# A change to a kernel

A Trainium2 kernel in Tile for eight cores. Each change is traced through the code before it is run; then its result is given, and at the end why.

## The inputs

From the reference program:

~~~python
D_MODEL = 1024
BATCH = 1
SEQ = 1024
DEPTH = 1
POOL_GROUPS = 4
POOL_WINDOWS = (2, 4, 8, 16)
POOL_GROUP_W = 128
POOL_W = POOL_GROUPS * POOL_GROUP_W
POOL_OUT_GROUP_W = D_MODEL // POOL_GROUPS
ATTN_HEADS = 16
HEAD_DIM = 64
ATTN_W = ATTN_HEADS * HEAD_DIM
Q_BLOCK = 128
N_BRANCH = 2
IN_W = POOL_W + 3 * ATTN_W + ATTN_HEADS + N_BRANCH * D_MODEL
PEER_HEADS = 8
N_KEYS = 128
N_EXPERTS = N_KEYS * N_KEYS
PEER_HALF = 128
PEER_KEY_DIM = 2 * PEER_HALF
PEER_TOPK = 16
TOK_CHUNK = 128
N_MOD = 6
EPS = 1e-6
NEG_INF = -1e30
kernel_name = "hybrid_pool_fox_peer_adaln_block"
_drawn_inputs = setup_float32
def setup_float32(seed: int = 0) -> dict:
    key = jax.random.key(0)
    ks = jax.random.split(key, 20)
    nrm = jax.random.normal
    d = D_MODEL
    x = nrm(ks[0], (BATCH, SEQ, d), jnp.float32)
    c = nrm(ks[1], (BATCH, d), jnp.float32)
    w_mod = nrm(ks[2], (DEPTH, d, N_MOD * d), jnp.float32) * (0.5 * d ** -0.5)
    b_mod = nrm(ks[3], (DEPTH, N_MOD * d), jnp.float32) * 0.02
    norm1_g = 1.0 + 0.02 * nrm(ks[4], (DEPTH, d), jnp.float32)
    w_in = nrm(ks[5], (DEPTH, d, IN_W), jnp.float32) * d ** -0.5
    b_f = jax.random.uniform(ks[6], (DEPTH, ATTN_HEADS), jnp.float32, 1.0, 4.0)
    w_pool = nrm(ks[7], (DEPTH, POOL_GROUPS, POOL_GROUP_W, POOL_OUT_GROUP_W), jnp.float32) * POOL_GROUP_W ** -0.5
    pool_scale = 1.0 + 0.02 * nrm(ks[8], (DEPTH, d), jnp.float32)
    w_out = nrm(ks[9], (DEPTH, d, d), jnp.float32) * d ** -0.5
    norm2_g = 1.0 + 0.02 * nrm(ks[10], (DEPTH, d), jnp.float32)
    peer_w_query = nrm(ks[11], (DEPTH, d, PEER_HEADS * PEER_KEY_DIM), jnp.float32) * d ** -0.5
    peer_sub_keys = nrm(ks[12], (DEPTH, PEER_HEADS, 2, N_KEYS, PEER_HALF), jnp.float32) * PEER_HALF ** -0.5
    peer_u = nrm(ks[13], (DEPTH, N_EXPERTS, d), jnp.float32) * d ** -0.5
    peer_v = nrm(ks[14], (DEPTH, N_EXPERTS, d), jnp.float32) * PEER_HEADS ** -0.5
    final_g = 1.0 + 0.02 * nrm(ks[15], (d,), jnp.float32)
    return {"x": x, "c": c, "w_mod": w_mod, "b_mod": b_mod, "norm1_g": norm1_g,
            "w_in": w_in, "b_f": b_f, "w_pool": w_pool, "pool_scale": pool_scale,
            "w_out": w_out, "norm2_g": norm2_g, "peer_w_query": peer_w_query,
            "peer_sub_keys": peer_sub_keys, "peer_u": peer_u, "peer_v": peer_v,
            "final_g": final_g}
def setup_float32(seed=0):
    import zlib
    import numpy as np
    out = dict(_drawn_inputs(seed))
    spreads = {}
    factors = {'norm1_g': 5.014, 'pool_scale': 19.243, 'norm2_g': 31.448, 'final_g': 7.76}
    for name, (base, spread) in spreads.items():
        noise = np.random.default_rng([zlib.crc32(name.encode()), seed]).standard_normal(out[name].shape)
        drawn = base * np.exp(spread * noise) if base else spread * noise
        out[name] = __import__('jax').numpy.asarray(drawn.astype(out[name].dtype))
    for name, factor in factors.items():
        out[name] = (out[name] * factor).astype(out[name].dtype)
    return out
def setup_inputs():
    return {k: jnp.asarray(v).astype(jnp.bfloat16) for k, v in setup_float32(0).items()}
~~~

## The kernel

This version passes the check below. Lines that stand in the diff are not repeated here, as marked.

~~~python
import numpy as np
import ml_dtypes
import concourse.bass as bass
from concourse import mybir
from concourse.kernels.custom_comms import mesh
ALL = ("core_a", "core_b", "hbm")
G = [list(range(8))]
F32 = mybir.dt.float32
BF = mybir.dt.bfloat16
U32 = mybir.dt.uint32
AF = mybir.ActivationFunctionType
OP = mybir.AluOpType
AX = mybir.AxisListType
K = 1024
def input_shard_spec():
    return {
        "x": (None, ALL, None),
        "w_mod": (None, None, ALL),
        "b_mod": (None, ALL),
        "b_f": (None, ALL),
        "w_pool": (None, ("core_a", "core_b"), None, "hbm"),
        "pool_scale": (None, ALL),
        "peer_u": (None, ALL, None),
        "peer_v": (None, ALL, None),
    }
def _tables():
    bf = ml_dtypes.bfloat16
    ident = np.eye(128, dtype=np.float32).astype(bf)
# ... lines 29 to 39 stand in the diff
        w = 2 ** (g + 1)
        for j in range(4):
            core[c, :, j] = 1.0 if j <= g else 0.0
# ... lines 43 to 48 stand in the diff
    V, S, P, T, SY = nc.vector, nc.scalar, nc.gpsimd, nc.tensor, nc.sync
    cst_np, core_np = _tables()
    cst_d = nc.inline_tensor(cst_np, name="cst_tab")
    core_d = nc.inline_tensor(core_np, name="core_tab")
    with tc.sbuf_pool(name="arena", bufs=1) as pool, tc.psum_pool(name="ps", bufs=1) as psp:
        def at(off_k, shape, dt, name, bufs=1):
            return pool.tile(shape, dt, name=name, tag=name, offset=int(off_k * K), bufs=bufs)
        misc = [192 * K]
        def keep(shape, dt, name):
            n = int(np.prod(shape[1:])) * mybir.dt.size(dt)
            o = misc[0]
            misc[0] += (n + 31) // 32 * 32
            return pool.tile(shape, dt, name=name, tag=name, offset=o, bufs=1)
        def psa(shape, dt, name):
# ... lines 63 to 78 stand in the diff
        S.dma_start(out=vraw[0:8, :], in_=ins["norm1_g"][0].rearrange("(k p) -> k p", p=128))
        S.dma_start(out=vraw[8:16, :], in_=ins["norm2_g"][0].rearrange("(k p) -> k p", p=128))
# ... lines 81 to 109 stand in the diff
                T.matmul(mps[:, f:f + 1], lhsT=wm[:, k, f * 128:(f + 1) * 128], rhs=cT[:, k:k + 1],
                         start=(k == 0), stop=(k == 7))
        vps = psa([128, 32], BF, "vps")
        T.transpose(vps[:, 0:31], vraw[:], ident[0:31, 0:31])
        vecs = keep([128, 31], F32, "vecs")
        V.tensor_copy(out=vecs[:], in_=vps[:, 0:31])
        msend = keep([128, 6], F32, "msend")
        V.tensor_tensor(out=msend[:], in0=mps[:, 0:6], in1=vecs[:, 25:31], op=OP.add)
        mod = keep([128, 48], F32, "mod")
        mesh.tile_mesh_allgather_device(tc, mod[:].rearrange("p (r f) -> p r f", r=8), msend[:],
                                        "R p f -> S p R f", replica_groups=G)
        sh1, sc1, gt1 = mod[:, 0:8], mod[:, 8:16], mod[:, 16:24]
        sh2, sc2, gt2 = mod[:, 24:32], mod[:, 32:40], mod[:, 40:48]
        g1s = keep([128, 8], F32, "g1s")
        V.scalar_tensor_tensor(out=g1s[:], in0=sc1, scalar=1.0, in1=vecs[:, 0:8], op0=OP.add, op1=OP.mult)
        g2s = keep([128, 8], F32, "g2s")
        V.scalar_tensor_tensor(out=g2s[:], in0=sc2, scalar=1.0, in1=vecs[:, 8:16], op0=OP.add, op1=OP.mult)
        ps05 = keep([128, 1], F32, "ps05")
        V.tensor_scalar(out=ps05[:], in0=vecs[:, 24:25], scalar1=0.5, scalar2=None, op0=OP.mult)
        epsT = keep([128, 1], F32, "epsT")
        V.memset(epsT[:], 1e-6)
        xps = psa([128, 8, 128], BF, "xps")
        for k in range(8):
            T.transpose(xps[:, k, :], xt[:, k * 128:(k + 1) * 128], ident)
        xT = keep([128, 8, 128], BF, "xT")
        V.tensor_copy(out=xT[:], in_=xps[:])
        def rstd_row(src, name, off):
            sq = at(off, [128, 8, 128], BF, name + "sq")
            S.activation(out=sq[:], in_=src, func=AF.Square)
            ssp = psa([128, 128], F32, name + "ss")
            for k in range(8):
                T.matmul(ssp[:], lhsT=ones, rhs=sq[:, k, :], start=(k == 0), stop=(k == 7))
            rr = keep([128, 128], F32, name + "rr")
            S.activation(out=rr[:], in_=ssp[:], func=AF.Sqrt, bias=epsT[:], scale=1.0 / 1024)
            V.reciprocal(out=rr[:], in_=rr[:])
            return rr
        def bc8(r):
            return r.unsqueeze(1).broadcast_to([128, 8, 128])
        rr1 = rstd_row(xT[:], "n1", 64)
# ... lines 149 to 242 stand in the diff
            for a in range(2):
                sps = psb([128, 1024], F32, "sps")
# ... lines 245 to 286 stand in the diff
                T.transpose(tp[:, k, :], ur[:, k * 128:(k + 1) * 128], ident)
            nc.any.tensor_copy(out=UT[:, j], in_=tp[:])
        x1 = keep([128, 8, 128], F32, "x1")
        for mh in range(2):
            t = psa([128, 4, 128], F32, "prj")
            for m in range(4):
                for r in range(8):
                    T.matmul(t[:, m, :], lhsT=wout[:, r, (mh * 4 + m) * 128:(mh * 4 + m + 1) * 128],
                             rhs=yrecv[:, r, :], start=(r == 0), stop=(r == 7))
            for m in range(4):
# ... lines 297 to 321 stand in the diff
            for m in range(4):
# ... lines 323 to 425 stand in the diff
            wrecv.append(wr)
        act = at(112, [128, 16, 2, 8, 64], BF, "act")
        for hf in range(2):
# ... lines 429 to 470 stand in the diff
~~~

## The check

Each version is built for the chip and then run in the instruction-level simulator with its race detector on. The run must end, and the outputs must be finite and agree with the reference within bounds. A version can fail by a data race, a semaphore race, a deadlock, NaN or inf, wrong values, a read of memory that it has not written, or a refusal by the build. The simulator fills memory that was never written with NaN and refuses most reads of bytes that still belong to an earlier tile. Tile gives a tile its slot at its first write; tiles of one tag take their slots in the order in which the code first writes them, while other ready work may be reordered; a deadlock over slots is found when the kernel is built.

## Change 1, to the kernel above

~~~diff
--- before.py
+++ after.py
@@ -29,11 +29,8 @@
     tri = np.where(np.arange(128)[None, :] <= np.arange(128)[:, None], 0.0, -1e30).astype(bf)
     iota = np.broadcast_to(np.arange(128, dtype=np.float32), (128, 128)).astype(bf)
     ones = np.ones((128, 128), dtype=bf)
-    sel = np.zeros((2, 128, 128), dtype=bf)
-    for a in range(2):
-        for s in range(3):
-            sel[a, 32 * s + a, :] = 1
-    cst = np.concatenate([ident, tri, iota, ones, sel[0], sel[1]], axis=1)
+    triu = (np.arange(128)[:, None] <= np.arange(128)[None, :]).astype(np.float32).astype(bf)
+    cst = np.concatenate([ident, tri, iota, ones, triu], axis=1)
     core = np.zeros((8, 128, 24), dtype=np.float32)
     for c in range(8):
         g = c // 2
@@ -43,6 +40,7 @@
         core[c, :, 4] = 1.0 / w
         for p in range(16):
             core[c, :, 5 + p] = 1.0 / min(p + 1, w)
+        core[c, 32, 21] = core[c, 96, 21] = -1.0
     return cst, core
 def kernel(tc, ins, outs):
     nc = tc.nc
@@ -63,16 +61,15 @@
             return psp.tile(shape, dt, name=name, tag="a", bufs=4)
         def psb(shape, dt, name):
             return psp.tile(shape, dt, name=name, tag="b", bufs=2)
-        pid = SY.partition_id()
+        pid = nc.partition_id()
         cT = keep([128, 8], BF, "cT")
         SY.dma_start(out=cT[:], in_=ins["c"][0, :].rearrange("(p k) -> p k", p=128))
         wm = at(48, [128, 8, 768], BF, "wm")
         SY.dma_start(out=wm[:], in_=ins["w_mod"][0].rearrange("(p k) e -> p k e", p=128))
-        cst = keep([128, 768], BF, "cst")
+        cst = keep([128, 640], BF, "cst")
         S.dma_start(out=cst[:], in_=cst_d[:, :])
         ident, tri, iota = cst[:, 0:128], cst[:, 128:256], cst[:, 256:384]
-        ones = cst[:, 384:512]
-        sel = [cst[:, 512:640], cst[:, 640:768]]
+        ones, triu = cst[:, 384:512], cst[:, 512:640]
         xt = at(60, [128, 1024], BF, "xt")
         S.dma_start(out=xt[:], in_=ins["x"][0])
         vraw = at(62, [31, 128], BF, "vraw")
@@ -81,29 +78,18 @@
         S.dma_start(out=vraw[16:24, :], in_=ins["final_g"].rearrange("(k p) -> k p", p=128))
         S.dma_start(out=vraw[24:25, :], in_=ins["pool_scale"][0].rearrange("(k p) -> k p", p=128))
         S.dma_start(out=vraw[25:31, :], in_=ins["b_mod"][0].rearrange("(k p) -> k p", p=128))
+        bfT = keep([128, 2], BF, "bfT")
+        S.dma_start(out=bfT[:], in_=ins["b_f"][0:1, :].broadcast_to([128, 2]))
+        wi = ins["w_in"][0].rearrange("(k p) e -> p k e", p=128)
+        wz = {}
+        wz["v"] = at(112, [128, 8, 130], BF, "wzv")
+        SY.dma_start(out=wz["v"][:, :, 0:128], in_=wi[:, :, bass.ds(pid * 128 + 2560, 128)])
+        SY.dma_start(out=wz["v"][:, :, 128:130], in_=wi[:, :, bass.ds(pid * 2 + 3584, 2)])
+        for n, (nm, base) in enumerate([("q", 512), ("k", 1536)]):
+            wz[nm] = at(114.25 + 2 * n, [128, 8, 128], BF, "wz" + nm)
+            SY.dma_start(out=wz[nm][:], in_=wi[:, :, bass.ds(pid * 128 + base, 128)])
         coreT = keep([128, 24], F32, "coreT")
         SY.dma_start(out=coreT[:], in_=core_d[bass.ds(pid, 1), :, :].rearrange("o p f -> (o p) f"))
-        bfT = keep([2, 1], BF, "bfT")
-        S.dma_start(out=bfT[:], in_=ins["b_f"][0].rearrange("(p o) -> p o", o=1))
-        wfb = at(124, [128, 8, 128], BF, "wfb")
-        P.memset(wfb[:], 0.0)
-        wi = ins["w_in"][0].rearrange("(k p) e -> p k e", p=128)
-        SY.dma_start(out=wfb[:, :, 0:2], in_=wi[:, :, bass.ds(pid * 2 + 3584, 2)])
-        wz = {}
-        for n, (nm, base) in enumerate([("q", 512), ("k", 1536), ("v", 2560), ("u", 0), ("ga", 3600), ("gb", 4624)]):
-            t = at(112 + 2 * n, [128, 8, 128], BF, "wz" + nm)
-            if nm == "u":
-                src = wi[:, :, bass.ds((pid // 2) * 128, 128)]
-            else:
-                src = wi[:, :, bass.ds(pid * 128 + base, 128)]
-            SY.dma_start(out=t[:], in_=src)
-            wz[nm] = t
-        wpool = keep([128, 128], BF, "wpool")
-        S.dma_start(out=wpool[:], in_=ins["w_pool"][0, 0])
-        wout = at(176, [128, 8, 1024], BF, "wout")
-        S.dma_start(out=wout[:], in_=ins["w_out"][0].rearrange("(k p) e -> p k e", p=128))
-        wq = at(80, [128, 8, 2048], BF, "wq")
-        S.dma_start(out=wq[:], in_=ins["peer_w_query"][0].rearrange("(k p) e -> p k e", p=128))
         mps = psa([128, 8], F32, "mps")
         for f in range(6):
             for k in range(8):
@@ -149,94 +135,142 @@
         xn = at(68, [128, 8, 128], F32, "xn")
         V.tensor_tensor(out=xn[:], in0=xT[:], in1=bc8(rr1[:]), op=OP.mult)
         hT = at(66, [128, 8, 128], BF, "hT")
+        last = None
         for k in range(8):
-            e = V if k % 2 else P
-            e.tensor_scalar(out=hT[:, k, :], in0=xn[:, k, :], scalar1=g1s[:, k:k + 1], scalar2=sh1[:, k:k + 1],
-                            op0=OP.mult, op1=OP.add)
-        hA = at(32, [128, 8, 8, 128], BF, "hA")
-        mesh.tile_mesh_allgather_device(tc, hA[:].rearrange("p r k t -> p r (k t)"),
-                                        hT[:].rearrange("p k t -> p (k t)"), "R p f -> S p R f", replica_groups=G)
-        def zmm(w, h, name):
-            t = psa([128, 4, 128], F32, name)
-            for k in range(8):
-                T.matmul(t[:], lhsT=w[:, k, :], rhs=hA[:, 4 * h:4 * h + 4, k, :], start=(k == 0), stop=(k == 7))
+            o, i_ = hT[:, k, :], xn[:, k, :]
+            if k % 3 == 2:
+                last = S.activation(out=o, in_=i_, func=AF.Identity, scale=g1s[:, k:k + 1], bias=sh1[:, k:k + 1])
+            else:
+                V.tensor_scalar(out=o, in0=i_, scalar1=g1s[:, k:k + 1], scalar2=sh1[:, k:k + 1],
+                                op0=OP.mult, op1=OP.add)
+        hA = at(32, [128, 2, 8, 4, 128], BF, "hA")
+        for kh in range(2):
+            mesh.tile_mesh_allgather_device(tc, hA[:, kh].rearrange("p r k t -> p r (k t)"),
+                                            hT[:, 4 * kh:4 * kh + 4].rearrange("p k t -> p (k t)"),
+                                            "R p f -> S p R f", replica_groups=G)
+        wpool = keep([128, 128], BF, "wpool")
+        skr = at(56, [128, 16, 128], BF, "skr")
+        wout = at(176, [128, 8, 1024], BF, "wout")
+        wq = at(80, [128, 8, 2048], BF, "wq")
+        with tc.issue_after(last.ins):
+            for n, (nm, base) in enumerate([("u", 0), ("ga", 3600), ("gb", 4624)]):
+                wz[nm] = at(118.25 + 2 * n, [128, 8, 128], BF, "wz" + nm)
+                if nm == "u":
+                    src = wi[:, :, bass.ds((pid // 2) * 128, 128)]
+                else:
+                    src = wi[:, :, bass.ds(pid * 128 + base, 128)]
+                S.dma_start(out=wz[nm][:], in_=src)
+            S.dma_start(out=wpool[:], in_=ins["w_pool"][0, 0])
+            S.dma_start(out=skr[:], in_=ins["peer_sub_keys"][0].rearrange("h s n c -> n (h s) c"))
+            S.dma_start(out=wout[:], in_=ins["w_out"][0].rearrange("(k p) e -> p k e", p=128))
+            for c4 in range(4):
+                S.dma_start(out=wq[:, 2 * c4:2 * c4 + 2, :],
+                            in_=ins["peer_w_query"][0, c4 * 256:(c4 + 1) * 256, :].rearrange("(k p) e -> p k e", p=128))
+        def zmm(w, hf, name):
+            t = psa([128, 512], F32, name)
+            for k in range(8):
+                T.matmul(t[:], lhsT=w[:, k, 0:128], rhs=hA[:, k // 4, 4 * hf:4 * hf + 4, k % 4, :],
+                         start=(k == 0), stop=(k == 7))
             return t
-        zf = at(72, [2, 1024], F32, "zf")
-        bff = keep([2, 1], F32, "bff")
-        V.tensor_copy(out=bff[:], in_=bfT[:])
-        for h in range(2):
-            t = zmm(wfb, h, "zfp")
-            V.tensor_scalar(out=zf[:, h * 512:(h + 1) * 512], in0=t[0:2].rearrange("p a b -> p (a b)"),
-                            scalar1=bff[:, 0:1], scalar2=None, op0=OP.add)
-        fa = at(76, [2, 1024], F32, "fa")
-        S.activation(out=fa[:], in_=zf[:], func=AF.Abs)
-        S.activation(out=fa[:], in_=fa[:], func=AF.Exp, scale=-1.0)
-        S.activation(out=fa[:], in_=fa[:], func=AF.Ln, bias=1.0)
-        V.scalar_tensor_tensor(out=fa[:], in0=zf[:], scalar=0.0, in1=fa[:], op0=OP.min, op1=OP.subtract)
-        onesf = at(64, [2, 1024], F32, "onesf")
-        P.memset(onesf[:], 1.0)
-        V.tensor_tensor_scan(out=zf[:], data0=onesf[:], data1=fa[:], initial=0.0, op0=OP.mult, op1=OP.subtract)
-        Fs = at(164, [128, 1024], BF, "Fs")
-        P.memset(Fs[:], 0.0)
-        V.tensor_copy(out=Fs[0:2], in_=zf[:])
-        V.tensor_tensor(out=fa[:], in0=zf[:], in1=Fs[0:2], op=OP.subtract)
-        V.tensor_copy(out=Fs[32:34], in_=fa[:])
-        fm = at(64, [2, 1024], BF, "fm")
-        V.tensor_copy(out=fm[:], in_=fa[:])
-        V.tensor_tensor(out=Fs[64:66], in0=fa[:], in1=fm[:], op=OP.subtract)
-        qz = [at(126, [128, 1024], BF, "qz0"), at(128, [128, 1024], BF, "qz1")]
+        def tk(ap, hf):
+            return ap[:, hf * 512:(hf + 1) * 512]
+        qz = [at(124.5, [128, 1024], BF, "qz0"), at(126.5, [128, 1024], BF, "qz1")]
+        kz = [at(128.5, [128, 1024], BF, "kz0"), at(130.5, [128, 1024], BF, "kz1")]
+        vz = [at(132.5, [128, 8, 128], BF, "vz0"), at(134.5, [128, 8, 128], BF, "vz1")]
+        lz = at(162.25, [128, 2, 2, 8, 128], BF, "lz")
+        us = [at(136.5, [128, 1040], F32, "us0"), at(140.75, [128, 1040], F32, "us1"), at(145, [128, 1040], F32, "us2")]
+        P.memset(lz[:], 0.0)
+        P.memset(vz[0][:, :, 64:128], 0.0)
+        P.memset(vz[1][:, :, 0:64], 0.0)
         P.memset(qz[0][64:128], 0.0)
         P.memset(qz[1][0:64], 0.0)
-        kT = at(130, [128, 1024], BF, "kT")
-        for h in range(2):
-            cs = slice(h * 512, (h + 1) * 512)
-            t = zmm(wz["q"], h, "zq").rearrange("p a b -> p (a b)")
-            S.activation(out=qz[0][0:64, cs], in_=t[0:64], func=AF.Copy, scale=0.125)
-            S.activation(out=qz[1][64:128, cs], in_=t[64:128], func=AF.Copy, scale=0.125)
-            t = zmm(wz["k"], h, "zk").rearrange("p a b -> p (a b)")
-            V.tensor_copy(out=kT[:, cs], in_=t)
-        vz = [at(132, [128, 8, 128], BF, "vz0"), at(134, [128, 8, 128], BF, "vz1")]
-        P.memset(vz[0][:, :, 64:128], 0.0)
-        P.memset(vz[1][:, :, 0:64], 0.0)
-        for q4 in range(2):
-            t = psa([128, 4, 128], F32, "zv")
-            for i in range(4):
-                for k in range(8):
-                    T.matmul(t[:, i, :], lhsT=hA[:, q4 * 4 + i, k, :], rhs=wz["v"][:, k, :],
-                             start=(k == 0), stop=(k == 7))
-            V.tensor_copy(out=vz[0][:, q4 * 4:q4 * 4 + 4, 0:64], in_=t[:, :, 0:64])
-            S.copy(out=vz[1][:, q4 * 4:q4 * 4 + 4, 64:128], in_=t[:, :, 64:128])
-        us = [at(144, [128, 1040], F32, "us0"), at(148.25, [128, 1040], F32, "us1"), at(136, [128, 1040], F32, "us2")]
+        P.memset(qz[0][64:65], 1.0)
+        P.memset(qz[0][96:97], 1.0)
+        P.memset(qz[1][0:1], 1.0)
+        P.memset(qz[1][32:33], 1.0)
         for u in us:
             P.memset(u[:, 0:16], 0.0)
-        for h in range(2):
-            t = zmm(wz["u"], h, "zu").rearrange("p a b -> p (a b)")
-            S.copy(out=us[0][:, 16 + h * 512:16 + (h + 1) * 512], in_=t)
-        cur = us[0]
-        for j in range(4):
-            nxt = us[1 + j % 2]
-            sh = 2 ** j
-            V.scalar_tensor_tensor(out=nxt[:, 16:], in0=cur[:, 16 - sh:1040 - sh], scalar=coreT[:, j:j + 1],
-                                   in1=cur[:, 16:], op0=OP.mult, op1=OP.add)
-            cur = nxt
-        pl = at(166, [128, 1024], BF, "pl")
-        V.scalar_tensor_tensor(out=pl[:], in0=cur[:, 16:], scalar=coreT[:, 4:5], in1=us[0][:, 16:],
-                               op0=OP.mult, op1=OP.subtract)
-        p16 = keep([128, 16], F32, "p16")
-        V.tensor_tensor(out=p16[:], in0=cur[:, 16:32], in1=coreT[:, 5:21], op=OP.mult)
-        V.tensor_tensor(out=pl[:, 0:16], in0=p16[:], in1=us[0][:, 16:32], op=OP.subtract)
-        yaG = at(170, [128, 1024], F32, "yaG")
-        tgb = at(140.25, [128, 1024], BF, "tgb")
-        for h in range(2):
-            cs = slice(h * 512, (h + 1) * 512)
-            t = zmm(wz["ga"], h, "zga").rearrange("p a b -> p (a b)")
-            S.activation(out=yaG[:, cs], in_=t, func=AF.Tanh, scale=0.5)
-            t = zmm(wz["gb"], h, "zgb").rearrange("p a b -> p (a b)")
-            S.activation(out=tgb[:, cs], in_=t, func=AF.Tanh, scale=0.5)
-            t2 = psa([128, 512], F32, "yap")
-            T.matmul(t2[:], lhsT=wpool[:], rhs=pl[:, cs], start=True, stop=True)
-            V.scalar_tensor_tensor(out=yaG[:, cs], in0=yaG[:, cs], scalar=1.0, in1=t2[:], op0=OP.add, op1=OP.mult)
-        ysend = at(168, [128, 8, 128], BF, "ysend")
+        for hf in range(2):
+            t = zmm(wz["q"], hf, "zq")
+            S.activation(out=tk(qz[0][0:64], hf), in_=t[0:64], func=AF.Copy, scale=0.125)
+            S.activation(out=tk(qz[1][64:128], hf), in_=t[64:128], func=AF.Copy, scale=0.125)
+            t = zmm(wz["k"], hf, "zk")
+            V.tensor_copy(out=tk(kz[0][0:64], hf), in_=t[0:64])
+            V.tensor_copy(out=tk(kz[1][64:128], hf), in_=t[64:128])
+        zf = keep([128, 8, 2], F32, "zf")
+        for i0, n in ((0, 3), (3, 3), (6, 2)):
+            t = psa([128, 3, 130], F32, "zv")
+            for i in range(n):
+                for k in range(8):
+                    T.matmul(t[:, i, :], lhsT=hA[:, k // 4, i0 + i, k % 4, :], rhs=wz["v"][:, k, :],
+                             start=(k == 0), stop=(k == 7))
+            V.tensor_tensor(out=zf[:, i0:i0 + n, :], in0=t[:, 0:n, 128:130],
+                            in1=bfT[:].unsqueeze(1).broadcast_to([128, n, 2]), op=OP.add)
+            V.tensor_copy(out=vz[0][:, i0:i0 + n, 0:64], in_=t[:, 0:n, 0:64])
+            S.copy(out=vz[1][:, i0:i0 + n, 64:128], in_=t[:, 0:n, 64:128])
+        fx = keep([128, 2, 8, 2], F32, "fx")
+        fe = keep([128, 8, 2], F32, "fe")
+        V.tensor_scalar(out=fe[:], in0=zf[:], scalar1=0.0, scalar2=-1.0, op0=OP.abs_max, op1=OP.mult)
+        S.activation(out=fe[:], in_=fe[:], func=AF.Exp)
+        S.activation(out=fe[:], in_=fe[:], func=AF.Ln, bias=1.0)
+        V.tensor_scalar(out=zf[:], in0=zf[:], scalar1=0.0, scalar2=None, op0=OP.min)
+        V.tensor_tensor(out=fx[:, 0], in0=fe[:], in1=zf[:], op=OP.subtract)
+        for a in range(2):
+            V.tensor_tensor_scan(out=fx[:, 1, :, a], data0=ones[:, 0:8], data1=fx[:, 0, :, a], initial=0.0,
+                                 op0=OP.mult, op1=OP.add)
+        V.tensor_tensor(out=fx[:, 1], in0=fx[:, 1], in1=fx[:, 0], op=OP.subtract)
+        fb = keep([128, 2, 2, 8, 2], BF, "fb")
+        V.tensor_copy(out=fb[:, 0], in_=fx[:])
+        V.tensor_tensor(out=fb[:, 1], in0=fx[:], in1=fb[:, 0], op=OP.subtract)
+        for s_ in range(2):
+            for a in range(2):
+                c0 = 64 * (1 - a)
+                for c1 in (c0, c0 + 32):
+                    (V if s_ else P).tensor_copy(out=lz[:, s_, :, :, c1], in_=fb[:, s_, :, :, a])
+        fps = psb([128, 1024], F32, "fps")
+        for i in range(8):
+            for n, (s_, kd) in enumerate(((0, 0), (0, 1), (1, 0), (1, 1))):
+                T.matmul(fps[:, i * 128:(i + 1) * 128], lhsT=lz[:, s_, kd, i, :], rhs=(ones if kd else triu),
+                         start=(n == 0), stop=(n == 3))
+        fhi = at(172, [128, 1024], BF, "fhi")
+        S.copy(out=fhi[:], in_=fps[:])
+        V.scalar_tensor_tensor(out=kz[0][64:128], in0=fhi[64:128], scalar=coreT[64:128, 21:22], in1=fps[64:128],
+                               op0=OP.mult, op1=OP.add)
+        V.scalar_tensor_tensor(out=kz[1][0:64], in0=fhi[0:64], scalar=coreT[0:64, 21:22], in1=fps[0:64],
+                               op0=OP.mult, op1=OP.add)
+        pl = at(48, [128, 1024], BF, "pl")
+        yaG = at(52, [128, 1024], F32, "yaG")
+        tgb = at(149.25, [128, 1024], BF, "tgb")
+        def pooling():
+            for hf in range(2):
+                t = zmm(wz["u"], hf, "zu")
+                S.copy(out=tk(us[0][:, 16:], hf), in_=t[:])
+            cur = us[0]
+            for j in range(4):
+                nxt = us[1 + j % 2]
+                sh = 2 ** j
+                P.scalar_tensor_tensor(out=nxt[:, 16:], in0=cur[:, 16 - sh:1040 - sh], scalar=coreT[:, j:j + 1],
+                                       in1=cur[:, 16:], op0=OP.mult, op1=OP.add)
+                cur = nxt
+            P.scalar_tensor_tensor(out=pl[:], in0=cur[:, 16:], scalar=coreT[:, 4:5], in1=us[0][:, 16:],
+                                   op0=OP.mult, op1=OP.subtract)
+            p16 = keep([128, 16], F32, "p16")
+            P.tensor_tensor(out=p16[:], in0=cur[:, 16:32], in1=coreT[:, 5:21], op=OP.mult)
+            P.tensor_tensor(out=pl[:, 0:16], in0=p16[:], in1=us[0][:, 16:32], op=OP.subtract)
+        def gates():
+            for hf in range(2):
+                t = zmm(wz["ga"], hf, "zga")
+                S.activation(out=tk(yaG[:], hf), in_=t[:], func=AF.Tanh, scale=0.5)
+                t = zmm(wz["gb"], hf, "zgb")
+                S.activation(out=tk(tgb[:], hf), in_=t[:], func=AF.Tanh, scale=0.5)
+            for hf in range(2):
+                cs = slice(hf * 512, (hf + 1) * 512)
+                t2 = psa([128, 512], F32, "yap")
+                T.matmul(t2[:], lhsT=wpool[:], rhs=pl[:, cs], start=True, stop=True)
+                V.scalar_tensor_tensor(out=yaG[:, cs], in0=yaG[:, cs], scalar=1.0, in1=t2[:], op0=OP.add, op1=OP.mult)
+        pooling()
+        gates()
+        ysend = at(50, [128, 8, 128], BF, "ysend")
         for i in range(8):
             L = (i + 1) * 128
             ybp = psa([128, 128], F32, "ybp")
@@ -245,42 +279,38 @@
                 D = L - 128
                 for o in range(0, D, 512):
                     n = min(512, D - o)
-                    T.matmul(sps[:, o:o + n], lhsT=qz[a][:, D:L], rhs=kT[:, o:o + n], start=True, stop=False)
-                    T.matmul(sps[:, o:o + n], lhsT=sel[a], rhs=Fs[:, o:o + n], start=False, stop=True)
-                T.matmul(sps[:, D:L], lhsT=qz[a][:, D:L], rhs=kT[:, D:L], start=True, stop=False)
-                T.matmul(sps[:, D:L], lhsT=sel[a], rhs=Fs[:, D:L], start=False, stop=False)
+                    T.matmul(sps[:, o:o + n], lhsT=qz[a][:, D:L], rhs=kz[a][:, o:o + n], start=True, stop=True)
+                T.matmul(sps[:, D:L], lhsT=qz[a][:, D:L], rhs=kz[a][:, D:L], start=True, stop=False)
                 T.matmul(sps[:, D:L], lhsT=ident, rhs=tri, start=False, stop=True)
                 st = pool.tile([128, 4], F32, name="st", tag="st", offset=(174 * K), bufs=4)
                 V.tensor_reduce(out=st[:, 0:1], in_=sps[:, 0:L], axis=AX.X, op=OP.max, negate=True)
-                p = at(152.5, [128, 1024], BF, "p", bufs=3)
+                p = at(151.25, [128, 1024], BF, "p", bufs=3)
                 S.activation(out=p[:, 0:L], in_=sps[:, 0:L], func=AF.Exp, bias=st[:, 0:1], accum_out=st[:, 1:2])
                 V.reciprocal(out=st[:, 2:3], in_=st[:, 1:2])
                 V.tensor_scalar(out=p[:, 0:L], in0=p[:, 0:L], scalar1=st[:, 2:3], scalar2=0.5, op0=OP.mult, op1=OP.mult)
                 ptp = psa([128, 8, 128], BF, "ptp")
                 for j in range(i + 1):
                     T.transpose(ptp[:, j, :], p[:, j * 128:(j + 1) * 128], ident)
-                pt = at(158.5, [128, 8, 128], BF, "pt", bufs=2)
+                pt = at(157.25, [128, 8, 128], BF, "pt", bufs=2)
                 nc.any.tensor_copy(out=pt[:, 0:i + 1, :], in_=ptp[:, 0:i + 1, :])
                 for j in range(i + 1):
                     T.matmul(ybp[:], lhsT=vz[a][:, j, :], rhs=pt[:, j, :], start=(a == 0 and j == 0),
                              stop=(a == 1 and j == i))
             cs = slice(i * 128, L)
-            yt = at(162.5, [128, 128], F32, "yt", bufs=2)
+            yt = at(161.25, [128, 128], F32, "yt", bufs=2)
             V.scalar_tensor_tensor(out=yt[:], in0=tgb[:, cs], scalar=1.0, in1=ybp[:], op0=OP.add, op1=OP.mult)
             V.scalar_tensor_tensor(out=ysend[:, i, :], in0=yaG[:, cs], scalar=ps05[:], in1=yt[:], op0=OP.mult, op1=OP.add)
         yrecv = keep([128, 8, 128], BF, "yrecv")
         mesh.tile_mesh_alltoall_device(tc, yrecv[:], ysend[:], replica_groups=G)
         UT = at(0, [128, 16, 8, 128], BF, "UT")
-        skr = at(60, [128, 16, 128], BF, "skr")
-        SY.dma_start(out=skr[:], in_=ins["peer_sub_keys"][0].rearrange("h s n c -> n (h s) c"))
-        skT = at(48, [128, 16, 128], BF, "skT")
+        skT = at(60, [128, 16, 128], BF, "skT")
         for b in range(2):
             tp = psa([128, 8, 128], BF, "tp")
             for k in range(8):
                 T.transpose(tp[:, k, :], skr[:, b * 8 + k, :], ident)
             nc.any.tensor_copy(out=skT[:, b * 8:b * 8 + 8, :], in_=tp[:])
         for j in range(16):
-            ur = at(72, [128, 1024], BF, "ur", bufs=4)
+            ur = at(64, [128, 1024], BF, "ur", bufs=8)
             SY.dma_start(out=ur[:], in_=ins["peer_u"][0, j * 128:(j + 1) * 128, :])
             tp = psa([128, 8, 128], BF, "tp")
             for k in range(8):
@@ -297,25 +327,32 @@
                 mm = mh * 4 + m
                 V.scalar_tensor_tensor(out=x1[:, mm, :], in0=t[:, m, :], scalar=gt1[:, mm:mm + 1], in1=xT[:, mm, :],
                                        op0=OP.mult, op1=OP.add)
-        rr2 = rstd_row(x1[:], "n2", 126)
-        xn2 = at(128, [128, 8, 128], F32, "xn2")
+        rr2 = rstd_row(x1[:], "n2", 112)
+        xn2 = at(114, [128, 8, 128], F32, "xn2")
         V.tensor_tensor(out=xn2[:], in0=x1[:], in1=bc8(rr2[:]), op=OP.mult)
-        h2T = keep([128, 8, 128], BF, "h2T")
-        for k in range(8):
-            e = V if k % 2 else P
-            e.tensor_scalar(out=h2T[:, k, :], in0=xn2[:, k, :], scalar1=g2s[:, k:k + 1], scalar2=sh2[:, k:k + 1],
-                            op0=OP.mult, op1=OP.add)
-        hall = at(64, [128, 8, 8, 128], BF, "hall")
-        mesh.tile_mesh_allgather_device(tc, hall[:].rearrange("p r k t -> p r (k t)"),
-                                        h2T[:].rearrange("p k t -> p (k t)"), "R p f -> S p R f", replica_groups=G)
-        qpT = at(52, [128, 16, 128], BF, "qpT")
-        sc = at(32, [128, 16, 128], F32, "sc")
+        h2T = keep([128, 2, 8, 64], BF, "h2T")
+        for hf in range(2):
+            for k in range(8):
+                o, i_ = h2T[:, hf, k, :], xn2[:, k, hf * 64:hf * 64 + 64]
+                if k % 3 == 2:
+                    S.activation(out=o, in_=i_, func=AF.Identity, scale=g2s[:, k:k + 1], bias=sh2[:, k:k + 1])
+                else:
+                    e = P if k == 4 else V
+                    e.tensor_scalar(out=o, in0=i_, scalar1=g2s[:, k:k + 1], scalar2=sh2[:, k:k + 1],
+                                    op0=OP.mult, op1=OP.add)
+        hall = at(64, [128, 2, 8, 8, 64], BF, "hall")
+        for hf in range(2):
+            mesh.tile_mesh_allgather_device(tc, hall[:, hf].rearrange("p r k t -> p r (k t)"),
+                                            h2T[:, hf].rearrange("p k t -> p (k t)"), "R p f -> S p R f",
+                                            replica_groups=G)
+        qpT = at(56, [128, 16, 128], BF, "qpT")
+        sc = at(160, [128, 16, 128], F32, "sc")
         for b in range(4):
             t = psa([128, 4, 128], F32, "qp")
             for m in range(4):
                 hp = b * 4 + m
                 for k in range(8):
-                    T.matmul(t[:, m, :], lhsT=wq[:, k, hp * 128:(hp + 1) * 128], rhs=h2T[:, k, :],
+                    T.matmul(t[:, m, :], lhsT=wq[:, k, hp * 128:(hp + 1) * 128], rhs=h2T[:, :, k, :],
                              start=(k == 0), stop=(k == 7))
             S.copy(out=qpT[:, b * 4:b * 4 + 4, :], in_=t[:])
             t = psa([128, 4, 128], F32, "scp")
@@ -323,103 +360,118 @@
                 hp = b * 4 + m
                 T.matmul(t[:, m, :], lhsT=qpT[:, hp, :], rhs=skT[:, hp, :], start=True, stop=True)
             S.copy(out=sc[:, b * 4:b * 4 + 4, :], in_=t[:])
-        v16 = at(40, [128, 16, 16], F32, "v16")
-        i16 = at(41, [128, 16, 16], U32, "i16")
+        ic16 = keep([128, 16, 16], BF, "ic16")
+        P.tensor_copy(out=ic16[:], in_=iota[:, 0:16].unsqueeze(2).broadcast_to([128, 16, 16]))
+        io8 = at(176, [128, 128, 8], BF, "io8")
+        P.tensor_copy(out=io8[:], in_=iota.unsqueeze(2).broadcast_to([128, 128, 8]))
+        Vt = at(32, [128, 16, 1024], BF, "Vt")
+        for q in range(4):
+            SY.dma_start(out=Vt[:, q * 4:q * 4 + 4, :],
+                         in_=ins["peer_v"][0, q * 512:(q + 1) * 512, :].rearrange("(j p) d -> p j d", p=128))
+        v16 = at(186, [128, 16, 16], F32, "v16")
+        i16 = at(187, [128, 16, 16], U32, "i16")
         NEG = -3.0e38
         for hp in range(16):
-            wk = at(56, [128, 128], F32, "wk", bufs=2)
+            wk = at(168, [128, 128], F32, "wk", bufs=2)
             V.max(out=v16[:, hp, 0:8], in_=sc[:, hp, :])
             V.max_index(out=i16[:, hp, 0:8], in_max=v16[:, hp, 0:8], in_values=sc[:, hp, :])
             V.match_replace(out=wk[:], in_to_replace=v16[:, hp, 0:8], in_values=sc[:, hp, :], imm_value=NEG)
             V.max(out=v16[:, hp, 8:16], in_=wk[:])
             V.max_index(out=i16[:, hp, 8:16], in_max=v16[:, hp, 8:16], in_values=wk[:])
-        ib = at(42, [128, 16, 16], BF, "ib")
+        ib = at(188, [128, 16, 16], BF, "ib")
         V.tensor_copy(out=ib[:], in_=i16[:])
+        ibv = ib[:].rearrange("p (h s) r -> p h s r", s=2)
+        ibx = []
+        for s_ in range(2):
+            t = at(80 + 4 * s_, [128, 8, 16, 16], BF, "ibx%d" % s_)
+            S.copy(out=t[:], in_=ibv[:, :, s_, :].unsqueeze(3).broadcast_to([128, 8, 16, 16]))
+            ibx.append(t)
         vv = v16[:].rearrange("p (h s) r -> p h s r", s=2)
         s1, s2 = vv[:, :, 0, :], vv[:, :, 1, :]
-        cd = at(43, [128, 8, 80], F32, "cd")
+        cd = at(188.5, [128, 8, 80], F32, "cd")
         V.tensor_tensor(out=cd[:, :, 0:64].rearrange("p h (a b) -> p h a b", a=8),
                         in0=s1[:, :, 0:8].unsqueeze(3).broadcast_to([128, 8, 8, 8]),
                         in1=s2[:, :, 0:8].unsqueeze(2).broadcast_to([128, 8, 8, 8]), op=OP.add)
         V.tensor_tensor(out=cd[:, :, 64:72], in0=s1[:, :, 0:1].broadcast_to([128, 8, 8]), in1=s2[:, :, 8:16], op=OP.add)
         V.tensor_tensor(out=cd[:, :, 72:80], in0=s2[:, :, 0:1].broadcast_to([128, 8, 8]), in1=s1[:, :, 8:16], op=OP.add)
-        gv = at(45.5, [128, 8, 16], F32, "gv")
-        gi = at(46, [128, 8, 16], U32, "gi")
+        gv = at(191, [128, 8, 16], F32, "gv")
+        gi = at(191.5, [128, 8, 16], U32, "gi")
         for h in range(8):
-            wk = at(57, [128, 80], F32, "wk2", bufs=2)
+            wk = at(169, [128, 80], F32, "wk2", bufs=2)
             V.max(out=gv[:, h, 0:8], in_=cd[:, h, :])
             V.max_index(out=gi[:, h, 0:8], in_max=gv[:, h, 0:8], in_values=cd[:, h, :])
             V.match_replace(out=wk[:], in_to_replace=gv[:, h, 0:8], in_values=cd[:, h, :], imm_value=NEG)
             V.max(out=gv[:, h, 8:16], in_=wk[:])
             V.max_index(out=gi[:, h, 8:16], in_max=gv[:, h, 8:16], in_values=wk[:])
-        gm = at(46.5, [128, 8, 16], F32, "gm")
+        gm = at(160, [128, 8, 16], F32, "gm")
         V.tensor_tensor(out=gm[:], in0=gv[:], in1=gv[:, :, 0:1].broadcast_to([128, 8, 16]), op=OP.subtract)
         S.activation(out=gm[:], in_=gm[:], func=AF.Exp)
         gs = keep([128, 8], F32, "gs")
         V.tensor_reduce(out=gs[:], in_=gm[:], axis=AX.X, op=OP.add)
         V.reciprocal(out=gs[:], in_=gs[:])
-        gb16 = at(47, [128, 128], BF, "gb16")
+        gb16 = at(166.5, [128, 128], BF, "gb16")
         V.tensor_tensor(out=gb16[:].rearrange("p (h k) -> p h k", h=8), in0=gm[:],
                         in1=gs[:].unsqueeze(2).broadcast_to([128, 8, 16]), op=OP.mult)
         gif = gi[:].rearrange("p h k -> p (h k)")
-        aI = at(47.25, [128, 128], U32, "aI")
+        aI = at(160.5, [128, 128], U32, "aI")
         V.tensor_single_scalar(out=aI[:], in_=gif, scalar=3, op=OP.logical_shift_right)
-        bI = at(56, [128, 128], U32, "bI")
+        bI = at(161, [128, 128], U32, "bI")
         V.tensor_single_scalar(out=bI[:], in_=gif, scalar=7, op=OP.bitwise_and)
-        pos = at(56.5, [128, 128], F32, "pos")
+        pos = at(161.5, [128, 128], F32, "pos")
         V.tensor_copy(out=pos[:], in_=gif)
-        m0 = at(57, [128, 128], F32, "m0")
+        m0 = at(162, [128, 128], F32, "m0")
         V.tensor_scalar(out=m0[:], in0=pos[:], scalar1=64.0, scalar2=None, op0=OP.is_lt)
-        m2 = at(57.5, [128, 128], F32, "m2")
+        m2 = at(162.5, [128, 128], F32, "m2")
         V.tensor_scalar(out=m2[:], in0=pos[:], scalar1=72.0, scalar2=None, op0=OP.is_ge)
-        af = at(58, [128, 128], F32, "af")
+        af = at(163, [128, 128], F32, "af")
         V.tensor_tensor(out=af[:], in0=aI[:], in1=m0[:], op=OP.mult)
-        t1 = at(58.5, [128, 128], F32, "t1")
+        t1 = at(163.5, [128, 128], F32, "t1")
         V.scalar_tensor_tensor(out=t1[:], in0=pos[:], scalar=-64.0, in1=m2[:], op0=OP.add, op1=OP.mult)
-        ab = at(59, [128, 128], BF, "ab")
+        ab = at(164, [128, 128], BF, "ab")
         V.tensor_tensor(out=ab[:], in0=af[:], in1=t1[:], op=OP.add)
-        bf_ = at(59.25, [128, 128], F32, "bf_")
+        bf_ = at(164.25, [128, 128], F32, "bf_")
         V.tensor_tensor(out=bf_[:], in0=bI[:], in1=m0[:], op=OP.mult)
         V.tensor_tensor(out=m0[:], in0=m0[:], in1=m2[:], op=OP.add)
         V.tensor_scalar(out=m0[:], in0=m0[:], scalar1=-1.0, scalar2=1.0, op0=OP.mult, op1=OP.add)
         V.scalar_tensor_tensor(out=t1[:], in0=pos[:], scalar=-56.0, in1=m0[:], op0=OP.add, op1=OP.mult)
-        bb = at(59.75, [128, 128], BF, "bb")
+        bb = at(164.75, [128, 128], BF, "bb")
         V.tensor_tensor(out=bb[:], in0=bf_[:], in1=t1[:], op=OP.add)
-        ibv = ib[:].rearrange("p (h s) r -> p h s r", s=2)
         rank = []
-        for s_, rk, off in ((0, ab, 60), (1, bb, 32)):
-            eq = at(off, [128, 8, 16, 16], BF, "eq%d" % s_)
+        for s_, rk in ((0, ab), (1, bb)):
+            eq = at(168 + 4 * s_, [128, 8, 16, 16], BF, "eq%d" % s_)
             V.tensor_tensor(out=eq[:],
-                            in0=rk[:].rearrange("p (h k) -> p h k", h=8).unsqueeze(3).broadcast_to([128, 8, 16, 16]),
-                            in1=iota[:, 0:16].unsqueeze(1).unsqueeze(1).broadcast_to([128, 8, 16, 16]), op=OP.is_equal)
-            V.tensor_tensor(out=eq[:], in0=eq[:], in1=ibv[:, :, s_, :].unsqueeze(2).broadcast_to([128, 8, 16, 16]),
-                            op=OP.mult)
-            ii = at(36 + 0.5 * s_, [128, 128], F32, "ii%d" % s_)
-            V.tensor_reduce(out=ii[:].rearrange("p (h k) -> p h k", h=8), in_=eq[:], axis=AX.X, op=OP.add)
-            iib = at(37 + 0.25 * s_, [128, 128], BF, "iib%d" % s_)
-            V.tensor_copy(out=iib[:], in_=ii[:])
+                            in0=rk[:].rearrange("p (h k) -> p h k", h=8).unsqueeze(2).broadcast_to([128, 8, 16, 16]),
+                            in1=ic16[:].unsqueeze(1).broadcast_to([128, 8, 16, 16]), op=OP.is_equal)
+            V.tensor_tensor(out=eq[:], in0=eq[:], in1=ibx[s_][:], op=OP.mult)
+            for w in (8, 4, 2):
+                V.tensor_tensor(out=eq[:, :, 0:w, :], in0=eq[:, :, 0:w, :], in1=eq[:, :, w:2 * w, :], op=OP.add)
+            iib = at(166 + 0.25 * s_, [128, 8, 16], BF, "iib%d" % s_)
+            V.tensor_tensor(out=iib[:], in0=eq[:, :, 0, :], in1=eq[:, :, 1, :], op=OP.add)
             rank.append(iib)
         trp = psa([128, 3, 128], BF, "trp")
-        T.transpose(trp[:, 0, :], rank[0][:], ident)
-        T.transpose(trp[:, 1, :], rank[1][:], ident)
+        T.transpose(trp[:, 0, :], rank[0][:].rearrange("p h k -> p (h k)"), ident)
+        T.transpose(trp[:, 1, :], rank[1][:].rearrange("p h k -> p (h k)"), ident)
         T.transpose(trp[:, 2, :], gb16[:], ident)
-        prT = at(38, [128, 3, 128], F32, "prT")
+        prT = keep([128, 3, 128], BF, "prT")
         V.tensor_copy(out=prT[:], in_=trp[:])
         wrecv = []
         for hf in range(2):
             ws = at(144 + 16 * hf, [128, 128, 64], BF, "ws%d" % hf)
-            for t4 in range(16):
-                wp = psa([128, 4, 128], F32, "wp")
-                for q in range(4):
-                    tk = hf * 64 + t4 * 4 + q
-                    o2 = at(48, [128, 128], BF, "o2", bufs=6)
-                    o1 = at(50, [128, 128], BF, "o1", bufs=6)
-                    V.tensor_scalar(out=o2[:], in0=iota, scalar1=prT[:, 1, tk:tk + 1], scalar2=None, op0=OP.is_equal)
-                    V.tensor_scalar(out=o1[:], in0=iota, scalar1=prT[:, 0, tk:tk + 1], scalar2=prT[:, 2, tk:tk + 1],
-                                    op0=OP.is_equal, op1=OP.mult)
-                    T.matmul(wp[:, q, :], lhsT=o2[:], rhs=o1[:], start=True, stop=True)
-                dst = ws[:, :, t4 * 4:t4 * 4 + 4].rearrange("p i t -> p t i")
-                S.copy(out=dst, in_=wp[:])
+            for t8 in range(8):
+                tk0 = hf * 64 + t8 * 8
+                def bc(n):
+                    return prT[:, n, tk0:tk0 + 8].unsqueeze(1).broadcast_to([128, 128, 8])
+                o2 = at(178, [128, 128, 8], BF, "o2", bufs=2)
+                o1 = at(182, [128, 128, 8], BF, "o1", bufs=2)
+                V.tensor_tensor(out=o2[:], in0=io8[:], in1=bc(1), op=OP.is_equal)
+                V.tensor_tensor(out=o1[:], in0=io8[:], in1=bc(0), op=OP.is_equal)
+                V.tensor_tensor(out=o1[:], in0=o1[:], in1=bc(2), op=OP.mult)
+                for q2 in range(2):
+                    wp = psa([128, 4, 128], F32, "wp")
+                    for q in range(4):
+                        T.matmul(wp[:, q, :], lhsT=o2[:, :, q2 * 4 + q], rhs=o1[:, :, q2 * 4 + q], start=True, stop=True)
+                    dst = ws[:, :, t8 * 8 + q2 * 4:t8 * 8 + q2 * 4 + 4].rearrange("p i t -> p t i")
+                    S.copy(out=dst, in_=wp[:])
             wr = at(80 + 16 * hf, [128, 8, 16, 64], BF, "wr%d" % hf)
             mesh.tile_mesh_alltoall_device(tc, wr[:].rearrange("p r j t -> p r (j t)"),
                                            ws[:].rearrange("p (s j) t -> p s (j t)", s=8), replica_groups=G)
@@ -429,42 +481,48 @@
             for j in range(16):
                 t = psb([128, 8, 64], F32, "g1")
                 for k in range(8):
-                    T.matmul(t[:], lhsT=UT[:, j, k, :], rhs=hall[:, :, k, hf * 64:hf * 64 + 64],
+                    T.matmul(t[:], lhsT=UT[:, j, k, :], rhs=hall[:, hf, :, k, :],
                              start=(k == 0), stop=(k == 7))
                 S.activation(out=act[:, j, hf], in_=t[:], func=AF.Gelu)
-        Vt = at(32, [128, 16, 1024], BF, "Vt")
-        for q in range(4):
-            SY.dma_start(out=Vt[:, q * 4:q * 4 + 4, :],
-                         in_=ins["peer_v"][0, q * 512:(q + 1) * 512, :].rearrange("(j p) d -> p j d", p=128))
-        ro = at(30, [128, 2, 8, 64], BF, "ro")
+        fg = vecs[:, 16:24]
+        def bk(ap, n):
+            return ap.unsqueeze(2).broadcast_to([128, 8, n])
         for hf in range(2):
             for j in range(16):
                 V.tensor_tensor(out=act[:, j, hf], in0=act[:, j, hf], in1=wrecv[hf][:, :, j, :], op=OP.mult)
-            rs = at(176 + 8 * hf, [128, 8, 8, 64], BF, "rs%d" % hf)
+        pieces = [(0, 0, 64), (1, 0, 32), (1, 32, 32)]
+        for pi, (hf, o, n) in enumerate(pieces):
+            rs = at((176, 184, 188)[pi], [128, 8, 8, n], BF, "rs%d" % pi)
             for m in range(8):
-                t = psa([128, 8, 64], F32, "g2")
+                t = psa([128, 8, n], F32, "g2")
                 for j in range(16):
-                    T.matmul(t[:], lhsT=Vt[:, j, m * 128:(m + 1) * 128], rhs=act[:, j, hf],
+                    T.matmul(t[:], lhsT=Vt[:, j, m * 128:(m + 1) * 128], rhs=act[:, j, hf, :, o:o + n],
                              start=(j == 0), stop=(j == 15))
                 nc.any.tensor_copy(out=rs[:, :, m, :], in_=t[:])
-            mesh.tile_mesh_reducescatter_device(tc, ro[:, hf].rearrange("p m t -> p (m t)"),
+            ro = at(4 * pi, [128, 8, n], BF, "ro%d" % pi)
+            mesh.tile_mesh_reducescatter_device(tc, ro[:].rearrange("p m t -> p (m t)"),
                                                 rs[:].rearrange("p s m t -> p s (m t)"), "R p S f -> S p f",
                                                 replica_groups=G)
-        x2 = at(0, [128, 8, 128], F32, "x2")
-        for hf in range(2):
+            t0 = hf * 64 + o
+            x2 = at(4 * pi + 1, [128, 8, n], F32, "x2%d" % pi)
+            V.tensor_tensor(out=x2[:], in0=ro[:], in1=bk(gt2, n), op=OP.mult)
+            V.tensor_tensor(out=x2[:], in0=x2[:], in1=x1[:, :, t0:t0 + n], op=OP.add)
+            sq = at(4 * pi + 3, [128, 8, n], BF, "sq%d" % pi)
+            S.activation(out=sq[:], in_=x2[:], func=AF.Square)
+            V.tensor_tensor(out=x2[:], in0=x2[:], in1=bk(fg, n), op=OP.mult)
+            ssp = psa([128, n], F32, "ssf")
+            for k in range(8):
+                T.matmul(ssp[:], lhsT=ones, rhs=sq[:, k, :], start=(k == 0), stop=(k == 7))
+            rr = at(16 + pi, [128, n], F32, "rrf%d" % pi)
+            S.activation(out=rr[:], in_=ssp[:], func=AF.Sqrt, bias=epsT[:], scale=1.0 / 1024)
+            V.reciprocal(out=rr[:], in_=rr[:])
+            ob = at(20 + pi, [128, 8, n], BF, "ob%d" % pi)
+            V.tensor_tensor(out=ob[:], in0=x2[:], in1=rr[:].unsqueeze(1).broadcast_to([128, 8, n]), op=OP.mult)
+            ops_ = psa([64, 8, 128], BF, "ops")
             for m in range(8):
-                V.scalar_tensor_tensor(out=x2[:, m, hf * 64:hf * 64 + 64], in0=ro[:, hf, m, :], scalar=gt2[:, m:m + 1],
-                                       in1=x1[:, m, hf * 64:hf * 64 + 64], op0=OP.mult, op1=OP.add)
-        rr3 = rstd_row(x2[:], "n3", 4)
-        ob = at(6, [128, 8, 128], BF, "ob")
-        for m in range(8):
-            V.scalar_tensor_tensor(out=ob[:, m, :], in0=x2[:, m, :], scalar=vecs[:, 16 + m:17 + m], in1=rr3[:],
-                                   op0=OP.mult, op1=OP.mult)
-        ops_ = psa([128, 8, 128], BF, "ops")
-        for m in range(8):
-            T.transpose(ops_[:, m, :], ob[:, m, :], ident)
-        fo = at(8, [128, 1024], BF, "fo")
-        V.tensor_copy(out=fo[:], in_=ops_[:].rearrange("p m d -> p (m d)"))
-        fa_ = at(10, [128, 8, 1024], BF, "fall")
-        mesh.tile_mesh_allgather_device(tc, fa_[:], fo[:], "R p f -> S p R f", replica_groups=G)
-        SY.dma_start(out=outs[0][0].rearrange("(r p) d -> p r d", p=128), in_=fa_[:])
+                T.transpose(ops_[0:n, m, :], ob[:, m, :], ident)
+            fo = at(24 + 2 * pi, [64, 1024], BF, "fo%d" % pi)
+            V.tensor_copy(out=fo[0:n], in_=ops_[0:n].rearrange("p m d -> p (m d)"))
+            fa_ = at((64, 80, 96)[pi], [64, 8, 1024], BF, "fall%d" % pi)
+            mesh.tile_mesh_allgather_device(tc, fa_[0:n], fo[0:n], "R p f -> S p R f", replica_groups=G)
+            SY.dma_start(out=outs[0][0].rearrange("(r p) d -> p r d", p=128)[t0:t0 + n], in_=fa_[0:n])
~~~

### Trace

1. Hunks in order.
 - Tables: `sel` removed, `triu` added, `cst` 768 to 640 columns, `core[c, 32, 21]` and `core[c, 96, 21]` set to -1.
 - Loads: `pid` for all engines, `bfT` [128, 2], `wzv` [128, 8, 130]; later weights go to the S queue under `issue_after(last.ins)`.
 - Gather: `hA` in two k halves, `zmm` re-indexed.
 - Forget gate: token-major `zf`, `fx`, `fb`, `lz`, `fps` (tag b), rows folded into `qz`/`kz`. Pooling moves to P.
 - Attention: one matmul per score range. `skr`, `skT`, `ur` move.
 - Second half: `h2T`/`hall` token-split; rank lookup and one-hots widened; `prT` BF; `Vt` earlier.
 - Tail: three pieces, each with its own reducescatter, norm, transpose, allgather and store.

2. Tables. `cst` is 5 × 128 = 640 columns, read as 0:128 to 512:640. `coreT` has 24 columns; 21 follows 5 + 15 = 20. No collision.

3. Loads. `wzv` is 2080 B from 112 KiB, ending below 114.25; `q`, `k`, `u`, `ga`, `gb` end at 124.25. The last forget column is 7 · 2 + 3584 + 2 = 3600, the base of `ga`. Both `wzv` parts are written before the `zv` matmuls. `last` is the k = 5 activation, on S, the engine that issues the block. Could `skr` (56 to 60) land on live `wm` (48 to 60)? Its first write waits for `wm`'s release, after the `mps` matmuls, which precede `last` in the data flow. No cycle.

4. Does `keep` overflow above 192 KiB? cT 32, cst 1280, bfT 32, coreT 96, vecs 128, msend 32, mod 192, g1s/g2s/ps05/epsT 128, xT 2048, n1rr 512, wpool 256: 4736. Then zf 64, fx 128, fe 64, fb 128, p16 64: 5184. Then yrecv 2048, x1 4096, n2rr 512, h2T 2048, ic16 512, gs 32, prT 768: 15200. The Trainium skill's SBUF page leaves about 208 KiB usable, so about 16 KiB here; it fits by roughly 1 KiB.

5. Gather and `zmm`. k = 0 reads `hA[:, 0, 4*hf.., 0]`, k = 5 reads `hA[:, 1, .., 1]`, k = 7 reads `hA[:, 1, .., 3]`; each half is filled from `hT[:, 4*kh:4*kh+4]`. Right elements. The output is [128, 512] while rhs is [128, 4, 128]: 512 elements each, in the same order. Whether the builder wants equal ranks is not printed; `qp` has the same form with 128 against 2 × 64. This stays a residual risk.

6. Forget values. `fe` is -|z|, then ln(1 + exp(-|z|)); minus min(z, 0) gives softplus(-z), finite. `zv` covers chunks 0–2, 3–5, 6–7 at 3 · 130 · 4 = 1560 B, inside one bank; the last trip reads only `0:n`. The scan runs over eight chunks with ones; subtracting `fx[:, 0]` makes it exclusive. `fps` for i = 0 adds hi and lo of kd 0 through `triu` and of kd 1 through `ones`: within-chunk prefix plus all earlier chunks. For i = 7, columns 896:1024 stay in the second bank. Each group of four finishes before the next `start`, which the skill's PSUM page allows: bits are cleared, not data.

7. Are all of `lz`, `qz`, `kz` written? `lz` is zeroed, then head 0 goes to columns 64 and 96 and head 1 to columns 0 and 32. `qz[0]` rows 64 and 96 become 1 after their block is zeroed. `kz[0][64:128]` is fully written: row 64 takes 0 · fhi + fps rounded, row 96 takes fps - fhi, since column 21 is -1 at 96. For head 1 the -1 at 32 serves. Other extra rows carry zero times zero. The sign matches the removed scan, which subtracted log-sigmoid. Two BF terms instead of three keep about 16 bits; at a sum near 1300 that is about 0.01 in a logit, below the rounding already in q and k.

8. Operand rules. `kz` updates take one PSUM input on V; `fhi` and its scalar start at the same partition. P reads only SBUF in pooling: `us`, `coreT`, `p16`; `pl` it only writes. The shift reads down to column 16 - 8 = 8 inside the zeroed 0:16. The output tile differs from the source each trip (us0→us1→us2→us1→us2). No operand here breaks a stated rule.

9. Attention space: tgb ends 151.25, p 157.25, pt 161.25, yt 162.25, then lz to 170.25; fhi 172–174, st 174. Nothing live overlaps. In tag a, `ptp` is first written before `ybp`, and `yap` waits only on P and S work that needs no later tag-a tile; no slot cycle.

10. Second half space. `ur` 64–80 with eight slots, then `hall` 64–80. `Vt` 32–64 covers `qpT` and `skT`; its loads wait for the scores, and nothing that the scores need follows them. `io8` 176–178, `o2` to 182, `o1` to 186, v16 to cd to 191, gi to 192. `ibx` 80–88 is replaced by `wr0` after the eq products. `ws1` 160–176 covers scratch such as `iib` and `gb16`, whose last readers are the transposes into `trp`; `prT` is now kept elsewhere. `prT` lies clear of `ws1`.

11. Rank and one-hot. `eq` is [h, r, k]; `ic16` holds r; `ibx` holds the index at r. Adds at w = 8, 4, 2 read disjoint halves, and one term is nonzero, so BF is exact. `o2[i, t]` compares i with `prT[:, 1, tk0 + t]`; q2 = 1, q = 3 uses t = 7 and writes ws column t8·8 + 7. The last is 63. Same product as the per-token form.

12. Tail. Pieces start at tokens 0, 64, 96 with n = 64, 32, 32, covering 128. `x2` is multiplied by `fg` only after `sq` and the residual add; Tile orders that write after read. `ops_[0:n]`, `fo[0:n]`, `fa_[0:n]` are written before use, and unwritten rows 32–63 are never read. `ro`, `x2`, `sq`, `rr`, `ob`, `fo` lie in 0–30, over `UT`, whose readers ended with `g1`. `fall` at 64, 80, 96 follows `hall` and `wr`. Could a remote write arrive on live `UT`? The ready handling is inside the mesh helper, not printed; the helper is given the tile.

13. Weighing. No certain fault was found. The riskiest new access is `kz[a]`'s position rows, closed by the full-block write `kz[0][64:128]` with `coreT[64:128, 21:22]`. What remains is builder acceptance of unequal ranks in matmuls and the helper's treatment of 64- and 32-partition gathers. The forecast is a pass.

Verdict before the run: it passes the check (chance of passing: 74 in 100).

### Result

The version was refused by the build.

~~~text
ValueError: I-493: Engine Pool is invalid for TensorScalarPtr instruction. Must be DVE. A scalar_tensor_tensor runs only on the Vector engine (DVE), and the compiler refuses the program. Use nc.vector.scalar_tensor_tensor
~~~

## Trying a fix

The message refuses a `scalar_tensor_tensor` (instruction `TensorScalarPtr`) on engine Pool: only the Vector engine may issue it. The change moved pooling from `V` to `P` and with it two printed calls. One writes `nxt[:, 16:]` and is traced four times, once per `j`; the other writes `pl[:]`. The message names no line, but both calls are of the refused form, so both need mending. Step 8 checked only that the operands of `P` lie in SBUF, not the opcode. A repair that keeps these calls has to supply an allowed engine, so both calls go to `V` with their operands unchanged. The two `P.tensor_tensor` calls for `p16` and `pl[:, 0:16]` are another operation and stay on `P`. Every other printed `scalar_tensor_tensor` is already on `V`, and the `tensor_scalar` on `P` was in the passing version.

~~~diff
--- before.py
+++ after.py
@@ -250,8 +250,8 @@
                 nxt = us[1 + j % 2]
                 sh = 2 ** j
-                P.scalar_tensor_tensor(out=nxt[:, 16:], in0=cur[:, 16 - sh:1040 - sh], scalar=coreT[:, j:j + 1],
+                V.scalar_tensor_tensor(out=nxt[:, 16:], in0=cur[:, 16 - sh:1040 - sh], scalar=coreT[:, j:j + 1],
                                        in1=cur[:, 16:], op0=OP.mult, op1=OP.add)
                 cur = nxt
-            P.scalar_tensor_tensor(out=pl[:], in0=cur[:, 16:], scalar=coreT[:, 4:5], in1=us[0][:, 16:],
+            V.scalar_tensor_tensor(out=pl[:], in0=cur[:, 16:], scalar=coreT[:, 4:5], in1=us[0][:, 16:],
                                    op0=OP.mult, op1=OP.subtract)
             p16 = keep([128, 16], F32, "p16")
~~~

Five traced instructions move to the engine that had them before, so this refusal cannot return from pooling. Tiles, offsets and arithmetic stay the same; the edges from `V` to the two remaining `P` calls are ordinary tile dependencies, and no tag-a slot order changes. The main risk is a second fault that the early refusal hid: matmul operands of unequal rank, the gathers over 64 or 32 partitions, or the reused arena space. A pass is more likely than not. Chance of passing: 77 in 100.

The patched version stopped with an error in the simulator.

~~~text
concourse.bass_interp.WorkerFailure: Worker process crashed during simulation: 1 (exit code 1), 2 (exit code 1), 3 (exit code 1), 4 (exit code 1), 5 (exit code 1), 6 (exit code 1), 7 (exit code 1), 8 (exit code 1)
Worker 1 raised NotImplementedError: DVE TensorScalarPtr wait:S[DVE_88]>=24 out=[dt.float32@fe_413_set:[[16, 128], [1, 16]]] in=[dt.float32@zf_335_set:[[16, 128], [1, 16]], 0, -1] op0=AluOpType.abs_max reverse0=False op1=AluOpType.mult reverse1=False apply_transpose=False is_tensor_scalar_addr=False is_scalar_tensor_tensor=False is_tensor_tensor_scan=False negate_second_output=False  update:S[DVE_88]++1 layer=timed_kernel: abs_max has no VectorE implementation on trn2 (neuron-cc rejects it); use GpSimd
(The other workers' errors are in this exception's `raised`, and on stderr.)
~~~

### A second try, on top of the first

The first fault is gone: the build accepted the patched version, and another fault, which it hid, now shows. Worker 1 names a DVE `TensorScalarPtr` from `zf` to `fe` with constants 0 and -1, `op0` `abs_max` and `op1` `mult`. The 16 elements in 128 partitions are 8 chunks times 2 heads, so the line is `V.tensor_scalar(out=fe[:], in0=zf[:], ...)`, which the change wrote in place of `AF.Abs` on `S`. The Vector engine has no `abs_max` on trn2. It is the only printed `abs_max`. The repair has to supply -|z| to the exponential on a supported path. GpSimd is the engine that the message offers; the pair `AF.Abs` and `AF.Exp` with `scale=-1.0` is chosen because the kernel before the change passed with it, and it keeps the token-major tiles.

~~~diff
--- before.py
+++ after.py
@@ -211,6 +211,6 @@
         fx = keep([128, 2, 8, 2], F32, "fx")
         fe = keep([128, 8, 2], F32, "fe")
-        V.tensor_scalar(out=fe[:], in0=zf[:], scalar1=0.0, scalar2=-1.0, op0=OP.abs_max, op1=OP.mult)
-        S.activation(out=fe[:], in_=fe[:], func=AF.Exp)
+        S.activation(out=fe[:], in_=zf[:], func=AF.Abs)
+        S.activation(out=fe[:], in_=fe[:], func=AF.Exp, scale=-1.0)
         S.activation(out=fe[:], in_=fe[:], func=AF.Ln, bias=1.0)
         V.tensor_scalar(out=zf[:], in0=zf[:], scalar1=0.0, scalar2=None, op0=OP.min)
~~~

`fe` holds |z|, then exp(-|z|), then ln(1 + exp(-|z|)), the same values as intended, and the later `min` into `zf` waits for the Abs read. No tile, offset or slot changes. The build has now accepted the matmul ranks and the arena, so what remains is what lies after this instruction: the mixed-dtype scan, the forget rows, the 64- and 32-partition gathers and the final values. These weigh moderately against a pass. Chance of passing: 82 in 100.

The patched version passed the check.

The pass confirms both cures together: no refusal returned and the values agree, though the patched version was not run on a chip. The unequal matmul ranks and the 64- and 32-partition gathers pass too. The patch adds no order beyond tile dependencies. It gives up most of pooling's move to Pool, whose two `P.tensor_tensor` calls stay there, and puts the absolute value back on `S`. Moving `abs_max` to GpSimd was not tried.

## Why change 1 failed

What decides both faults is whether the engine has the operation, whatever memory the operands lie in; the rules come from the two messages. `scalar_tensor_tensor` belongs to the Vector engine alone, and on trn2 that engine has no `abs_max`. Before the change these lines were safe: pooling ran on `V` and the absolute value was `AF.Abs` on `S`. The first refusal hid the second fault.

On a chip. The build refuses this version, so no program exists and nothing reaches a chip.

The trace in hindsight. Step 8 missed the first fault. What it says of the operands is true, but it set out only to check operand rules, noted "P reads only SBUF in pooling", and closed with "No operand here breaks a stated rule". It tested memory access and partitions, but not whether `scalar_tensor_tensor` exists on `P`. The printed code gave the cue: the removed lines were `V.scalar_tensor_tensor`, and every other printed call of that name is on `V`. The move deserved to be named as the main risk; step 13 put the residual risk on matmul ranks and gathers, which both passed once the two faults were mended.

Step 6 passed over the new `op0=OP.abs_max`: it took the value of `fe` as -|z| and did not ask whether `V` has the operation. The second run stopped there. The removed `AF.Abs` line was the cue.

Two details of the trace are wrong and play no part in the result. Step 1 gives attention one matmul per score range, but the diagonal range `sps[:, D:L]` keeps a second one, with `tri`. Step 3 calls 3600 the last forget column; 3600 is the end of that range, so the last column is 3599.

To carry over. When a change moves an instruction to another engine or gives it a new ALU operation, check that this engine has this operation, apart from the operands' memory: on trn2 `scalar_tensor_tensor` is refused on Pool and `abs_max` on the Vector engine. After one such refusal, look through the change for the next.
